# Transformer block with adaptive modulation, three mixing branches and convolutional feed-forward

A Trainium2 kernel in Tile, and a series of changes to it. Each change is traced through the code, then its result is given.

The kernel streams float32 weights through `raws`, splits each block, except those of `w_ada`, into a high and a low F32R part in `hls`, and accumulates three products per pair on the tensor engine into the three `acc` PSUM slots. One list `items` drives everything: loads run four items ahead, splits two ahead, evacuations wait in `pending`, and smaller steps for attention, pooling and the gating unit are popped from `side` after each weight item. Nearly every activation lives in a 4 KiB tile of the tag `p4`, which has 22 slots, and the modulation vectors of sections 2 to 5 are computed by multiply-add chains in four `row` slots, while sections 0 and 1 go through the tensor engine in `ada_pe`. Tile orders readers behind writers with semaphores, and, when all slots of a tag are held, gives a new tile a slot once an earlier tile of the tag has had its last access.

## The inputs

The reference program's inputs, by name, type and shape:

~~~text
x: float32 [1, 256, 2048]
c: float32 [1, 2048]
g_pre_mix: float32 [1, 2048]
g_post_mix: float32 [1, 2048]
g_pre_ffn: float32 [1, 2048]
g_post_ffn: float32 [1, 2048]
w_ada: float32 [1, 2048, 12288]
b_ada: float32 [1, 12288]
w_in: float32 [1, 2048, 9216]
b_in: float32 [1, 9216]
sgu_norm_g: float32 [1, 512]
sgu_w: float32 [1, 8, 128, 128]
sgu_b: float32 [1, 8, 128]
pool_w: float32 [1, 4, 128, 128]
pool_scale: float32 [1, 512]
w_sgu_out: float32 [1, 512, 2048]
w_moba_out: float32 [1, 512, 2048]
w_pool_out: float32 [1, 512, 2048]
w_out: float32 [1, 2048, 2048]
w_up: float32 [1, 2048, 11264]
w_conv: float32 [1, 3, 11264]
b_conv: float32 [1, 11264]
w_down: float32 [1, 5632, 2048]
~~~

## The kernel

This version passes the check below.

~~~python
from collections import deque
from contextlib import ExitStack
import concourse.bass as bass
import concourse.tile as tile
from concourse import mybir
from concourse.masks import make_identity
from concourse._compat import with_exitstack
F32 = mybir.dt.float32
F32R = mybir.dt.float32r
AF = mybir.ActivationFunctionType
ALU = mybir.AluOpType
AX = mybir.AxisListType
P = 128
T = 256
D = 2048
KT = D // P
BW = 512
NH = 8
HD = 64
DFF = 11 * D // 4
NJ = DFF // BW
EPS = 1e-6
P4_BUFS = 22
RAW_BUFS = 4
HL_BUFS = 6
LOAD_AHEAD = 4
SPLIT_AHEAD = 2
SPLITS = (2, 2, 4, 4, 4)
GATES_PRE = (0,)
ADA2 = tuple((sec, cb) for sec in (4, 3, 2) for cb in range(4))
ADA2_PE = ()
ADA2_CUTS = (0, 6)
@with_exitstack
def kernel_body(
    ctx: ExitStack, tc: tile.TileContext,
    x, c, g_pre_mix, g_post_mix, g_pre_ffn, g_post_ffn, w_ada, b_ada, w_in, b_in,
    sgu_norm_g, sgu_w, sgu_b, pool_w, pool_scale, w_sgu_out, w_moba_out, w_pool_out,
    w_out, w_up, w_conv, b_conv, w_down, out,
):
    nc = tc.nc
    x, out = x[0], out[0]
    w_ada, w_in, w_out, w_up, w_down = w_ada[0], w_in[0], w_out[0], w_up[0], w_down[0]
    w_branch = (w_sgu_out[0], w_moba_out[0], w_pool_out[0])
    cp = ctx.enter_context(tc.tile_pool(name="cp", bufs=1))
    pp4 = ctx.enter_context(tc.tile_pool(name="p4", bufs=P4_BUFS))
    raws = ctx.enter_context(tc.tile_pool(name="raws", bufs=RAW_BUFS))
    hls = ctx.enter_context(tc.tile_pool(name="hls", bufs=HL_BUFS))
    accs = ctx.enter_context(tc.tile_pool(name="accs", bufs=4))
    ps_acc = ctx.enter_context(tc.tile_pool(name="ps_acc", bufs=3, space=bass.MemoryType.PSUM))
    ps_misc = ctx.enter_context(tc.tile_pool(name="ps_misc", bufs=2, space=bass.MemoryType.PSUM))
    def p4(name, shape=(4, 256), dt=F32):
        return pp4.tile([P, *shape], dt, name=name, tag="p4")
    def acc_ps(name):
        return ps_acc.tile([P, 4, 256], F32, name=name, tag="acc")
    def misc_ps(name):
        return ps_misc.tile([P, 512], F32, name=name, tag="misc")
    def row512(name):
        return accs.tile([P, 512], F32, name=name, tag="row")
    def ldma(dst, src):
        tc.keep_in_program_order(nc.sync.dma_start(dst, src))
    def bcast(src, off, n):
        return bass.AP(tensor=src.tensor, offset=src.offset + off, ap=[[0, P], [1, n]])
    def rows(src, off, n):
        return bass.AP(tensor=src.tensor, offset=src.offset + off, ap=[[P, n], [1, P]])
    crow = cp.tile([16, P], F32, name="crow")
    nc.sync.dma_start(crow, rows(c, 0, 16))
    xq = {}
    def load_x(q, late_):
        xq[q] = p4(f"x{q}", (2, 512))
        (ldma if late_ else nc.sync.dma_start)(xq[q], x[:, q * 512:(q + 1) * 512].rearrange("(a p) n -> p a n", p=P))
    for q in range(4):
        load_x(q, False)
    t1 = cp.tile([108, P], F32, name="t1")
    t2 = cp.tile([96, P], F32, name="t2")
    nc.scalar.dma_start(t2, rows(b_ada, 0, 96))
    nc.scalar.dma_start(t1[0:16], rows(g_pre_mix, 0, 16))
    nc.scalar.dma_start(t1[16:32], rows(g_pre_ffn, 0, 16))
    nc.scalar.dma_start(t1[32:104], rows(b_in, 0, 72))
    nc.scalar.dma_start(t1[104:108], rows(pool_scale, 0, 4))
    ident = cp.tile([P, P], F32, name="ident")
    make_identity(nc, ident)
    ones = cp.tile([P, P], F32, name="ones")
    nc.vector.memset(ones, 1.0)
    inv32 = cp.tile([P, 1], F32, name="inv32")
    nc.vector.memset(inv32, 1.0 / 32.0)
    eps = cp.tile([P, 1], F32, name="eps")
    nc.vector.memset(eps, EPS)
    crow_s = cp.tile([16, P], F32, name="crow_s")
    nc.scalar.activation(crow_s, crow, AF.Silu)
    cond = cp.tile([P, 16], F32, name="cond")
    pt = misc_ps("pt_c")
    nc.tensor.transpose(pt[:, :16], crow_s, ident[:16, :16])
    nc.vector.tensor_copy(cond, pt[:, :16])
    condrep = cp.tile([P, 16, 32], F32, name="condrep")
    nc.vector.tensor_copy(condrep, cond[:, :, None].to_broadcast([P, 16, 32]))
    cols = cp.tile([P, 108], F32, name="cols")
    bada = cp.tile([P, 96], F32, name="bada")
    gpm, gpf, bin_c, psc = cols[:, 0:16], cols[:, 16:32], cols[:, 32:104], cols[:, 104:108]
    bq = cp.tile([P, 4], F32, name="bq")
    def load_cols():
        pt = misc_ps("pt_t1")
        nc.tensor.transpose(pt[:, :108], t1, ident[:108, :108])
        nc.vector.tensor_copy(cols, pt[:, :108])
        pt = misc_ps("pt_t2")
        nc.tensor.transpose(pt[:, :96], t2, ident[:96, :96])
        nc.vector.tensor_copy(bada, pt[:, :96])
        nc.vector.tensor_scalar(bq, bin_c[:, 8:12], 0.125, None, op0=ALU.mult)
    dist = cp.tile([P, 384], F32, name="dist")
    nc.gpsimd.iota(dist[:, 0:128], pattern=[[-1, 128]], base=0, channel_multiplier=1,
                   allow_small_or_imprecise_dtypes=True)
    nc.gpsimd.iota(dist[:, 128:384], pattern=[[-1, 256]], base=128, channel_multiplier=1,
                   allow_small_or_imprecise_dtypes=True)
    nc.gpsimd.affine_select(out=dist[:, 0:128], in_=dist[:, 0:128], pattern=[[-1, 128]],
                            compare_op=ALU.is_ge, fill=1.0e30, base=0, channel_multiplier=1)
    nc.gpsimd.affine_select(out=dist[:, 128:384], in_=dist[:, 128:384], pattern=[[-1, 256]],
                            compare_op=ALU.is_ge, fill=1.0e30, base=128, channel_multiplier=1)
    rcnt = cp.tile([P, 4, 16], F32, name="rcnt")
    nc.gpsimd.iota(rcnt, pattern=[[0, 4], [1, 16]], base=1, channel_multiplier=0,
                   allow_small_or_imprecise_dtypes=True)
    for gi in range(4):
        nc.vector.tensor_scalar(rcnt[:, gi], rcnt[:, gi], float(2 ** (gi + 1)), None, op0=ALU.min)
    nc.vector.reciprocal(rcnt, rcnt)
    s1 = cp.tile([P, 16], F32, name="s1")
    sh1 = cp.tile([P, 16], F32, name="sh1")
    s2 = cp.tile([P, 16], F32, name="s2")
    sh2 = cp.tile([P, 16], F32, name="sh2")
    late = {}
    def load_mix_params():
        late["bvb"] = bvb = cp.tile([P, 2, 512], F32, name="bvb")
        ldma(bvb[:, 0], bcast(b_in, 512, 512))
        ldma(bvb[:, 1], bcast(b_in, 2048, 512))
        late["sng"] = sng = cp.tile([P, 512], F32, name="sng")
        ldma(sng, bcast(sgu_norm_g, 0, 512))
        late["poolw"] = poolw = cp.tile([P, 4, 128], F32, name="poolw")
        ldma(poolw, pool_w[0].rearrange("g c d -> c g d"))
        late["bsb"] = bsb = cp.tile([P, 4, 128], F32, name="bsb")
        for half in range(2):
            ldma(
                bsb[half * 64:half * 64 + 64],
                bass.AP(tensor=sgu_b.tensor, offset=sgu_b.offset + half * 128,
                        ap=[[0, 64], [256, 4], [1, 128]]))
    cv = cp.tile([P, 4, 88], F32, name="cv")
    def load_conv_params():
        for i in range(4):
            t3 = row512(f"t3_{i}")
            src = rows(w_conv, i * 2 * DFF, 88) if i < 3 else rows(b_conv, 0, 88)
            ldma(t3[:88, :128], src)
            late["t3", i] = t3
    def conv_param_cols():
        pt = misc_ps("pt_t3")
        for i in range(4):
            nc.tensor.transpose(pt[:, i * 88:i * 88 + 88], late["t3", i][:88, :128], ident[:88, :88])
        nc.vector.tensor_copy(cv, pt[:, :352].rearrange("p (a b) -> p a b", a=4))
    def rstd_from_sums(ss, name, n=D):
        r = cp.tile([P, 2], F32, name=name)
        nc.vector.tensor_reduce(r, ss, axis=AX.X, op=ALU.add)
        nc.scalar.activation(r, r, AF.Sqrt, bias=eps, scale=1.0 / n)
        nc.vector.reciprocal(r, r)
        return r
    def sum_squares(src, ss, q):
        for tt in range(2):
            junk = row512("junk")
            nc.scalar.activation(junk, src[:, tt], AF.Square, accum_out=ss[:, tt, q:q + 1])
    def diag_of(r, name):
        d = cp.tile([P, 2, P], F32, name=name, tag="diag")
        for tt in range(2):
            nc.vector.tensor_scalar(d[:, tt], ident, r[:, tt:tt + 1], None, op0=ALU.mult)
        return d
    def scaled_transpose(xq, d, kk, name):
        pt = misc_ps(name)
        for a in range(2):
            for tt in range(2):
                nc.tensor.matmul(pt[:, a * 256 + tt * 128:a * 256 + tt * 128 + 128],
                                 xq[:, tt, (kk + a) * 128:(kk + a + 1) * 128], d[:, tt],
                                 start=True, stop=True)
        return pt
    def split_act(dst_h, dst_l, src):
        nc.scalar.activation(dst_h, src, AF.Copy)
        nc.vector.tensor_tensor(dst_l, src, dst_h.bitcast(F32), op=ALU.subtract)
    def mm_b(ps, w, act, first, last):
        n = len(w)
        for i, (wh, wl) in enumerate(w):
            xh, xl = act(i)
            for nb in range(4):
                s = slice(nb * 128, nb * 128 + 128)
                st = first and i == 0 and nb % 2 == 0
                sp = last and i == n - 1
                nc.tensor.matmul(ps[:, nb], wh[:, s], xh, start=st, stop=False, skip_group_check=True)
                nc.tensor.matmul(ps[:, nb], wh[:, s], xl, start=False, stop=False, skip_group_check=True)
                nc.tensor.matmul(ps[:, nb], wl[:, s], xh, start=False, stop=sp, skip_group_check=True)
    def mm_a(ps, w, act, first, last):
        n = len(w)
        psv = ps.rearrange("p (a b) t -> p a (b t)", a=2)
        for i, (wh, wl) in enumerate(w):
            xh, xl = act(i)
            for tt in range(2):
                s = slice(tt * 128, tt * 128 + 128)
                st = first and i == 0
                sp = last and i == n - 1
                nc.tensor.matmul(psv[:, tt], xh[:, s], wh, start=st, stop=False)
                nc.tensor.matmul(psv[:, tt], xh[:, s], wl, start=False, stop=False)
                nc.tensor.matmul(psv[:, tt], xl[:, s], wh, start=False, stop=sp)
    items = []
    side = deque()
    pending = []
    def w_item(src, k0, nk, c0, *uses):
        w = 512 * len(uses)
        items.append(dict(kind="w", src=src[k0 * P:(k0 + nk) * P, c0:c0 + w], nk=nk, w=w, use=uses))
    def load(it):
        raw = raws.tile([P, 2048], F32, name="raw", tag="raw")
        v = raw[:, :it["nk"] * it["w"]].rearrange("p (k n) -> p k n", n=it["w"])
        nc.sync.dma_start(v, it["src"].rearrange("(k p) n -> p k n", p=P))
        it["raw"] = v
    def prep(it):
        if it["kind"] == "w":
            it["hl"] = []
            for u in range(it["w"] // 512):
                cs = slice(u * 512, u * 512 + 512)
                hl = []
                for k in range(0, it["nk"], 2):
                    n = min(2, it["nk"] - k)
                    h = hls.tile([P, 2, 512], F32R, name="wh", tag="wh")
                    l = hls.tile([P, 2, 512], F32R, name="wl", tag="wl")
                    nc.scalar.activation(h[:, :n], it["raw"][:, k:k + n, cs], AF.Copy)
                    nc.vector.tensor_tensor(l[:, :n], it["raw"][:, k:k + n, cs], h[:, :n].bitcast(F32),
                                            op=ALU.subtract)
                    hl += [(h[:, a], l[:, a]) for a in range(n)]
                it["hl"].append(hl)
        elif it["kind"] == "adad":
            it["use"](it["raw"])
    def fin_col(src, scale, sec, kt0, n):
        ps = misc_ps("fin")
        for i in range(n):
            nc.tensor.matmul(ps[:, i:i + 1], src[:, i * 128:i * 128 + 128], scale,
                             start=True, stop=True)
        b = bada[:, sec * 16 + kt0:sec * 16 + kt0 + n]
        if sec in (1, 4):
            dst, g = (s1, gpm) if sec == 1 else (s2, gpf)
            d = dst[:, kt0:kt0 + n]
            nc.vector.tensor_tensor(d, ps[:, :n], b, op=ALU.add)
            nc.vector.scalar_tensor_tensor(d, d, 1.0, g[:, kt0:kt0 + n], op0=ALU.add, op1=ALU.mult)
        else:
            d = (sh1 if sec == 0 else sh2)[:, kt0:kt0 + n]
            nc.vector.tensor_tensor(d, ps[:, :n], b, op=ALU.add)
    def ada_pe(sec, kt0, n):
        w = n * P
        kc = 16
        while kc * w > 2048:
            kc //= 2
        st = {}
        res = []
        for k0 in range(0, 16, kc):
            def use(raw, k0=k0):
                if k0 == 0:
                    st["ps"] = misc_ps("gemv")
                for kk in range(kc):
                    k = k0 + kk
                    q = k % 4
                    nc.tensor.matmul(st["ps"][q * 32:q * 32 + 32, :w], condrep[:, k], raw[:, kk],
                                     start=k < 4, stop=k >= 12)
                if k0 + kc == 16:
                    r = row512("grow")
                    nc.scalar.activation(r[:, :w], st["ps"][:, :w], AF.Copy)
                    fin_col(r, inv32, sec, kt0, n)
            c0 = sec * D + kt0 * P
            res.append(dict(kind="adap", src=w_ada[k0 * P:(k0 + kc) * P, c0:c0 + w], nk=kc, w=w, use=use))
        return res
    gtg = {}
    def ada_dve(sec, cb):
        st = {}
        res = []
        row = sec in (2, 5)
        for k0 in range(0, 16, 4):
            def use(raw, k0=k0):
                if k0 == 0:
                    st["a"], st["b"] = row512("acca"), row512("accb")
                    if row:
                        nc.vector.memset(st["a"], 0.0)
                        off = sec * D + cb * 512
                        ldma(st["a"][0:1], bass.AP(
                            tensor=b_ada.tensor, offset=b_ada.offset + off, ap=[[0, 1], [1, 512]]))
                for kk in range(4):
                    k = k0 + kk
                    a = st["b" if k % 2 == 0 else "a"]
                    sc = cond[:, k:k + 1]
                    if k == 0 or (k == 1 and not row):
                        nc.vector.tensor_scalar(a, raw[:, kk], sc, None, op0=ALU.mult)
                    else:
                        nc.vector.scalar_tensor_tensor(a, raw[:, kk], sc, a, op0=ALU.mult, op1=ALU.add)
                if k0 == 12:
                    a = st["a"]
                    nc.vector.tensor_tensor(a, a, st["b"], op=ALU.add)
                    def fin():
                        if row:
                            ps = misc_ps("gtrow")
                            nc.tensor.matmul(ps, ones, a, start=True, stop=True)
                            g = gtg[sec, cb // 2][:, cb % 2]
                            nc.vector.tensor_tensor(g, ps, g, op=ALU.mult)
                        else:
                            fin_col(a, ones[:, 0:1], sec, cb * 4, 4)
                    side.appendleft([fin])
            c0 = sec * D + cb * 512
            res.append(dict(kind="adad", src=w_ada[k0 * P:(k0 + 4) * P, c0:c0 + 512], nk=4, w=512, use=use))
        return res
    def load_gtg(sec):
        src = g_post_mix if sec == 2 else g_post_ffn
        for h in range(2):
            t = cp.tile([P, 2, 512], F32, name=f"gtg{sec}_{h}", tag=f"gtg{h}")
            ldma(t, bcast(src, h * 1024, 1024))
            gtg[sec, h] = t
    ss1 = cp.tile([P, 2, 4], F32, name="ss1")
    xn = {}
    def x_stats():
        for q in range(4):
            sum_squares(xq[q], ss1, q)
        r = rstd_from_sums(ss1, "r1")
        d = diag_of(r, "diag1")
        for q in range(4):
            xn[q] = p4(f"xn{q}")
            for a in range(2):
                pt = scaled_transpose(xq[q], d, a * 2, "ptx")
                nc.vector.tensor_copy(xn[q][:, a * 2:a * 2 + 2].rearrange("p a t -> p (a t)"), pt)
            del xq[q]
    hh, hl = {}, {}
    def make_h(kt0, n):
        q, o = kt0 // 4, kt0 % 4
        if o == 0:
            hh[q], hl[q] = p4(f"hh{q}", dt=F32R), p4(f"hl{q}", dt=F32R)
        v = xn[q][:, o:o + n]
        for i in range(n):
            k = kt0 + i
            nc.vector.tensor_scalar(v[:, i], v[:, i], s1[:, k:k + 1], sh1[:, k:k + 1],
                                    op0=ALU.mult, op1=ALU.add)
        split_act(hh[q][:, o:o + n], hl[q][:, o:o + n], v)
    def h_of(kt0):
        return lambda i: (hh[(kt0 + i) // 4][:, (kt0 + i) % 4], hl[(kt0 + i) // 4][:, (kt0 + i) % 4])
    part = {}
    gate = {}
    def bias4(dst, src, func, col0, scale=1.0, bias=None):
        for nb in range(4):
            b = bin_c[:, col0 + nb:col0 + nb + 1] if bias is None else bias[:, nb:nb + 1]
            nc.scalar.activation(dst[:, nb], src[:, nb], func, bias=b, scale=scale)
    def v2(t):
        return t.rearrange("p (a b) t -> p a (b t)", a=2)
    def fin_block(name):
        p = part[name]
        if name == "u":
            bias4(p, p, AF.Gelu_apprx_tanh, 0)
        elif name == "v":
            nc.vector.tensor_tensor(v2(p), v2(p), late["bvb"][:, 0:1].to_broadcast([P, 2, 512]), op=ALU.add)
            nc.scalar.activation(p, p, AF.Gelu_apprx_tanh)
        elif name == "q":
            bias4(p, p, AF.Identity, 8, scale=0.125, bias=bq)
        elif name == "k":
            bias4(p, p, AF.Identity, 12)
        elif name == "a":
            nc.vector.tensor_tensor(v2(p), v2(p), late["bvb"][:, 1:2].to_broadcast([P, 2, 512]), op=ALU.add)
        elif name == "z":
            bias4(p, p, AF.Identity, 20)
    def gate_name(b, j):
        return f"g{b}{j}"
    def block_cols(name):
        if name[0] == "g":
            return 3072 + int(name[1]) * D + int(name[2]) * 512
        return 512 * "uvqkaz".index(name)
    cur = {}
    def block_use(name, kt0, nk, final, full):
        first = full and kt0 == 0 or not full
        def use(hl_):
            if first:
                cur[name] = acc_ps("ps_" + name)
            ps = cur[name]
            last = final if full else True
            (mm_a if name in "va" else mm_b)(ps, hl_, h_of(kt0), first, last)
            if not last:
                return
            def evac():
                if full:
                    g = gate[name] = p4(name)
                    b, j = int(name[1]), int(name[2])
                    bias4(g, ps, AF.Sigmoid, 24 + b * 16 + j * 4)
                    return
                if kt0 == 0:
                    part[name] = p4("part_" + name)
                    nc.scalar.activation(part[name], ps, AF.Copy)
                else:
                    nc.vector.tensor_tensor(part[name], part[name], ps, op=ALU.add)
                if final and name[0] != "g":
                    fin_block(name)
                elif final:
                    gate[name] = part[name]
            pending.append(evac)
        return use
    def block_items(names, kt0, nk, final, full):
        m = max(1, 4 // nk)
        while names:
            g = [names[0]]
            while len(g) < min(m, len(names)) and block_cols(names[len(g)]) == block_cols(g[0]) + 512 * len(g):
                g.append(names[len(g)])
            w_item(w_in, kt0, nk, block_cols(g[0]), *[block_use(x_, kt0, nk, final, full) for x_ in g])
            names = names[len(g):]
    def presplit_sigmoids(names):
        def f():
            for name in names:
                b, j = int(name[1]), int(name[2])
                bias4(gate[name], gate[name], AF.Sigmoid, 24 + b * 16 + j * 4)
        return f
    yh, yl = {}, {}
    def y_tiles(b):
        yh[b], yl[b] = p4(f"yh{b}", dt=F32R), p4(f"yl{b}", dt=F32R)
    sg = {}
    def sgu_w_load():
        sg["w"] = p4("sguw", (8, 128))
        ldma(sg["w"], sgu_w[0].rearrange("g t s -> t g s"))
        nc.gpsimd.affine_select(out=sg["w"], in_=sg["w"], pattern=[[0, 8], [-1, 128]],
                                compare_op=ALU.is_ge, fill=0.0, base=0, channel_multiplier=1)
    def sgu_wT():
        sg["wT"] = p4("sguwT", (8, 128))
        for h in range(2):
            pt = misc_ps("pt_w")
            for g in range(4):
                nc.tensor.transpose(pt[:, g * 128:g * 128 + 128], sg["w"][:, h * 4 + g], ident)
            nc.vector.tensor_copy(sg["wT"][:, h * 4:h * 4 + 4].rearrange("p a b -> p (a b)"), pt)
    def sgu_ln():
        gv = v2(part["v"])
        st = cp.tile([P, 2, 6], F32, name="bnst")
        mv = cp.tile([P, 2, 2], F32, name="bnmv")
        for tt in range(2):
            nc.vector.bn_stats(st[:, tt], gv[:, tt])
            nc.vector.bn_aggr(mv[:, tt], st[:, tt])
        rs = cp.tile([P, 2], F32, name="bnrs")
        nc.scalar.activation(rs, mv[:, :, 1], AF.Sqrt, bias=eps)
        nc.vector.reciprocal(rs, rs)
        nm = cp.tile([P, 2], F32, name="bnnm")
        for tt in range(2):
            nc.vector.scalar_tensor_tensor(nm[:, tt:tt + 1], mv[:, tt, 0:1], -1.0, rs[:, tt:tt + 1],
                                           op0=ALU.mult, op1=ALU.mult)
            nc.scalar.activation(gv[:, tt], gv[:, tt], AF.Identity, bias=nm[:, tt:tt + 1],
                                 scale=rs[:, tt:tt + 1])
        nc.vector.tensor_tensor(gv, gv, late["sng"][:, None, :].to_broadcast([P, 2, 512]), op=ALU.mult)
    def sgu_mix():
        vn = v2(part["v"])
        ps = acc_ps("sgu_ps")
        for cch in range(2):
            for g in range(8):
                o = (g % 2) * 64
                nc.tensor.matmul(ps[o:o + 64, g // 2, cch * 128:cch * 128 + 128],
                                 vn[:, cch, g * 64:g * 64 + 64], sg["wT"][:, g],
                                 start=True, stop=True)
        sg["ps"] = ps
    def sgu_fin():
        m = p4("sgu_m")
        for cch in range(2):
            s = slice(cch * 128, cch * 128 + 128)
            nc.vector.tensor_tensor(m[:, :, s], sg["ps"][:, :, s], late["bsb"], op=ALU.add)
        nc.vector.tensor_tensor(m, m, part["u"], op=ALU.mult)
        y_tiles(0)
        split_act(yh[0], yl[0], m)
        del part["u"], part["v"]
    pl = {}
    def pool_sums():
        z = part["z"]
        a, b = p4("pool_a"), p4("pool_b")
        src, bufs = z, (a, b)
        pl["w"] = []
        for lev in range(4):
            k = 1 << lev
            dst = bufs[lev % 2]
            nc.vector.tensor_tensor(dst[:, lev:, k:], src[:, lev:, k:], src[:, lev:, :-k], op=ALU.add)
            nc.scalar.activation(dst[:, lev:, :k], src[:, lev:, :k], AF.Copy)
            pl["w"].append(dst[:, lev])
            src = dst
        pl["p"] = b
    def pool_means():
        z = part["z"]
        hd = cp.tile([P, 4, 16], F32, name="pool_head")
        for gi in range(4):
            w = pl["w"][gi]
            nc.vector.tensor_tensor(hd[:, gi], w[:, :16], rcnt[:, gi], op=ALU.mult)
            nc.vector.scalar_tensor_tensor(w, w, 0.5 ** (gi + 1), z[:, gi], op0=ALU.mult, op1=ALU.subtract)
            nc.vector.tensor_tensor(w[:, :16], hd[:, gi], z[:, gi, :16], op=ALU.subtract)
    def pool_mm():
        ps = pl["ps"] = acc_ps("pool_ps")
        for gi in range(4):
            nc.tensor.matmul(ps[:, gi], late["poolw"][:, gi], pl["w"][gi], start=True, stop=True)
    def pool_fin():
        y = p4("pool_y")
        for gi in range(4):
            nc.vector.tensor_scalar(y[:, gi], pl["ps"][:, gi], psc[:, gi:gi + 1], None, op0=ALU.mult)
        y_tiles(2)
        split_act(yh[2], yl[2], y)
        del part["z"]
        pl.clear()
    at = {}
    def at_alloc():
        at["s1"] = [p4(f"s1_{g}") for g in range(2)]
        at["s0"] = p4("s0", (8, 128))
    def qk_of(h):
        o = (h % 2) * 64
        return part["q"][o:o + 64, h // 2], part["k"][o:o + 64, h // 2]
    def slope(h):
        return -(2.0 ** -(h + 1))
    def at_s1(g):
        ps = [misc_ps(f"at_s1_{par}") for par in range(2)]
        for i in range(2):
            for par in range(2):
                q, k = qk_of(g * 4 + i * 2 + par)
                nc.tensor.matmul(ps[par][:, i * 256:i * 256 + 256], q[:, 128:256], k, start=True, stop=True)
        for par in range(2):
            for i in range(2):
                h = i * 2 + par
                nc.vector.scalar_tensor_tensor(at["s1"][g][:, h], dist[:, 128:384], slope(g * 4 + h),
                                               ps[par][:, i * 256:i * 256 + 256], op0=ALU.mult, op1=ALU.add)
    def at_s0():
        ps = [misc_ps(f"at_s0_{par}") for par in range(2)]
        for i in range(4):
            for par in range(2):
                q, k = qk_of(i * 2 + par)
                nc.tensor.matmul(ps[par][:, i * 128:i * 128 + 128], q[:, 0:128], k[:, 0:128],
                                 start=True, stop=True)
        for par in range(2):
            for i in range(4):
                h = i * 2 + par
                nc.vector.scalar_tensor_tensor(at["s0"][:, h], dist[:, 0:128], slope(h),
                                               ps[par][:, i * 128:i * 128 + 128], op0=ALU.mult, op1=ALU.add)
    at_mx = cp.tile([P, 16], F32, name="at_mx")
    at_sm = cp.tile([P, 16], F32, name="at_sm")
    def at_max():
        for g in range(2):
            nc.vector.tensor_reduce(at_mx[:, g * 4:g * 4 + 4], at["s1"][g], axis=AX.X, op=ALU.max)
        nc.vector.tensor_reduce(at_mx[:, 8:16], at["s0"], axis=AX.X, op=ALU.max)
        nc.vector.tensor_scalar(at_mx, at_mx, -1.0, None, op0=ALU.mult)
    def at_exp(lo, hi):
        for i in range(lo, hi):
            t = at["s1"][i // 4][:, i % 4] if i < 8 else at["s0"][:, i - 8]
            nc.scalar.activation(t, t, AF.Exp, bias=at_mx[:, i:i + 1], accum_out=at_sm[:, i:i + 1])
    def at_norm():
        nc.vector.reciprocal(at_sm, at_sm)
        for i in range(16):
            t = at["s1"][i // 4][:, i % 4] if i < 8 else at["s0"][:, i - 8]
            nc.scalar.activation(t, t, AF.Copy, scale=at_sm[:, i:i + 1])
    def at_pt_alloc():
        at["pt0"] = [p4(f"pt0_{g}") for g in range(2)]
        at["pt1"] = p4("pt1", (8, 128))
    def at_pt0(h0):
        pt = misc_ps("at_pt0")
        for i in range(2):
            h = h0 + i
            nc.tensor.transpose(pt[:, i * 256:i * 256 + 128], at["s0"][:, h], ident)
            nc.tensor.transpose(pt[:, i * 256 + 128:i * 256 + 256], at["s1"][h // 4][:, h % 4, 0:128], ident)
        nc.scalar.activation(at["pt0"][h0 // 4][:, h0 % 4:h0 % 4 + 2].rearrange("p a b -> p (a b)"),
                             pt, AF.Copy)
    def at_pt1(h0):
        pt = misc_ps("at_pt1")
        for i in range(4):
            h = h0 + i
            nc.tensor.transpose(pt[:, i * 128:i * 128 + 128], at["s1"][h // 4][:, h % 4, 128:256], ident)
        nc.scalar.activation(at["pt1"][:, h0:h0 + 4].rearrange("p a b -> p (a b)"), pt, AF.Copy)
    def at_pv(h0):
        va = v2(part["a"])
        if h0 == 0:
            y_tiles(1)
        ps = misc_ps("at_pv")
        for i in range(4):
            h = h0 + i
            o = (h % 2) * 64
            c0 = (i // 2) * 256
            nc.tensor.matmul(ps[o:o + 64, c0:c0 + 256], va[:, 0, h * 64:h * 64 + 64],
                             at["pt0"][h // 4][:, h % 4], start=True, stop=False)
            nc.tensor.matmul(ps[o:o + 64, c0 + 128:c0 + 256], va[:, 1, h * 64:h * 64 + 64],
                             at["pt1"][:, h], start=False, stop=True)
        nb = h0 // 2
        split_act(yh[1][:, nb:nb + 2].rearrange("p a b -> p (a b)"),
                  yl[1][:, nb:nb + 2].rearrange("p a b -> p (a b)"), ps)
    def at_done():
        at.clear()
        del part["q"], part["k"], part["a"]
    mh, ml = {}, {}
    def branch_item(b, j):
        def use(w):
            ps = acc_ps("ps_br")
            mm_b(ps, w, lambda i: (yh[b][:, i], yl[b][:, i]), True, True)
            def evac():
                g = gate[gate_name(b, j)]
                nc.vector.tensor_tensor(g, g, ps, op=ALU.mult)
                if b:
                    g0 = gate[gate_name(0, j)]
                    nc.vector.tensor_tensor(g0, g0, g, op=ALU.add)
                    del gate[gate_name(b, j)]
                if b == 2:
                    mh[j], ml[j] = p4(f"mh{j}", dt=F32R), p4(f"ml{j}", dt=F32R)
                    split_act(mh[j], ml[j], g0)
                    del gate[gate_name(0, j)]
            pending.append(evac)
        w_item(w_branch[b], 0, 4, j * 512, use)
    ss2 = cp.tile([P, 2, 4], F32, name="ss2")
    ss3 = cp.tile([P, 2, 4], F32, name="ss3")
    ss4 = cp.tile([P, 2, 4], F32, name="ss4")
    yg = {}
    x2 = {}
    def out_item(n, kc):
        def use(w):
            if kc == 0:
                cur["o"] = acc_ps("ps_out")
            ps = cur["o"]
            mm_a(ps, w, lambda i: (mh[kc][:, i], ml[kc][:, i]), kc == 0, kc == 3)
            if kc == 3:
                def evac():
                    yg[n] = p4(f"yg{n}", (2, 512))
                    nc.vector.tensor_tensor(yg[n], v2(ps), gtg[2, n // 2][:, n % 2:n % 2 + 1]
                                            .to_broadcast([P, 2, 512]), op=ALU.mult)
                    sum_squares(v2(ps), ss2, n)
                pending.append(evac)
        w_item(w_out, kc * 4, 4, n * 512, use)
    def residual():
        r = rstd_from_sums(ss2, "r2")
        for n in range(4):
            x2[n] = xq[n]
        for tt in range(2):
            for n in range(4):
                nc.vector.scalar_tensor_tensor(x2[n][:, tt], yg[n][:, tt], r[:, tt:tt + 1], x2[n][:, tt],
                                               op0=ALU.mult, op1=ALU.add)
                junk = row512("junk2")
                nc.scalar.activation(junk, x2[n][:, tt], AF.Square, accum_out=ss3[:, tt, n:n + 1])
        r = rstd_from_sums(ss3, "r3")
        late["d2"] = diag_of(r, "diag2")
        yg.clear()
    def make_h2(q):
        hh[q], hl[q] = p4(f"h2h{q}", dt=F32R), p4(f"h2l{q}", dt=F32R)
        hf = p4(f"h2f{q}")
        for a in range(2):
            pt = scaled_transpose(x2[q], late["d2"], a * 2, "ptx2")
            for i in range(2):
                o = a * 2 + i
                k = q * 4 + o
                src = pt[:, i * 256:i * 256 + 256]
                nc.scalar.activation(hf[:, o], src, AF.Identity, scale=s2[:, k:k + 1], bias=sh2[:, k:k + 1])
                nc.scalar.activation(hh[q][:, o], src, AF.Identity, scale=s2[:, k:k + 1], bias=sh2[:, k:k + 1])
                nc.vector.tensor_tensor(hl[q][:, o], hf[:, o], hh[q][:, o].bitcast(F32), op=ALU.subtract)
    zc = {}
    ah, al = {}, {}
    y2 = {}
    def up_item(j, half, kc):
        c0 = half * DFF + j * 512
        key = (j, half)
        def use(w):
            if kc == 0:
                cur[key] = acc_ps("ps_up")
            if j == 0 and half == 0:
                make_h2(kc)
            ps = cur[key]
            mm_b(ps, w, h_of(kc * 4), kc == 0, kc == 3)
            if kc == 3:
                del cur[key]
                def conv(nb):
                    def f():
                        if nb == 0:
                            zc[key] = p4(f"zc{half}")
                        z = zc[key]
                        m = half * (NJ * 4) + j * 4 + nb
                        nc.scalar.activation(z[:, nb], ps[:, nb], AF.Identity, scale=cv[:, 2, m:m + 1],
                                             bias=cv[:, 3, m:m + 1])
                        nc.vector.scalar_tensor_tensor(z[:, nb, 1:], ps[:, nb, :-1], cv[:, 1, m:m + 1],
                                                       z[:, nb, 1:], op0=ALU.mult, op1=ALU.add)
                        nc.vector.scalar_tensor_tensor(z[:, nb, 2:], ps[:, nb, :-2], cv[:, 0, m:m + 1],
                                                       z[:, nb, 2:], op0=ALU.mult, op1=ALU.add)
                        if nb == 3 and half == 0:
                            nc.scalar.activation(z, z, AF.Gelu_apprx_tanh)
                        if nb == 3 and half == 1:
                            g = zc.pop((j, 0))
                            nc.vector.tensor_tensor(z, g, z, op=ALU.mult)
                            ah[j], al[j] = p4("ah", dt=F32R), p4("al", dt=F32R)
                            split_act(ah[j], al[j], z)
                            del zc[key]
                    return f
                side.append([conv(0), conv(1)])
                side.append([conv(2), conv(3)])
        w_item(w_up, kc * 4, 4, c0, use)
    def down_item(j, n):
        def use(w):
            ps = acc_ps("ps_dn")
            mm_a(ps, w, lambda i: (ah[j][:, i], al[j][:, i]), True, True)
            def evac():
                if j == 0:
                    y2[n] = p4(f"y2_{n}", (2, 512))
                    nc.scalar.activation(y2[n], v2(ps), AF.Copy)
                else:
                    nc.vector.tensor_tensor(y2[n], y2[n], v2(ps), op=ALU.add)
                if j == NJ - 1:
                    sum_squares(y2[n], ss4, n)
                    nc.vector.tensor_tensor(y2[n], y2[n], gtg[5, n // 2][:, n % 2:n % 2 + 1]
                                            .to_broadcast([P, 2, 512]), op=ALU.mult)
                if n == 3:
                    del ah[j], al[j]
            pending.append(evac)
        w_item(w_down, j * 4, 4, n * 512, use)
    def finish():
        r = rstd_from_sums(ss4, "r4")
        for n in range(4):
            for tt in range(2):
                nc.vector.scalar_tensor_tensor(x2[n][:, tt], y2[n][:, tt], r[:, tt:tt + 1], x2[n][:, tt],
                                               op0=ALU.mult, op1=ALU.add)
                (nc.sync if tt else nc.scalar).dma_start(
                    out[tt * P:(tt + 1) * P, n * 512:(n + 1) * 512], x2[n][:, tt])
    def call(fn):
        items.append(dict(kind="call", use=fn))
    def mix(a, b):
        global_n = len(a)
        res, bi = [], 0
        for i, it in enumerate(a):
            res.append(it)
            want = (i + 1) * len(b) // global_n
            res += b[bi:want]
            bi = want
        return res + b[bi:]
    def take_items(fn):
        n = len(items)
        fn()
        res = items[n:]
        del items[n:]
        return res
    pre = list("uvqkaz") + [gate_name(b, j) for b in range(3) for j in GATES_PRE]
    starts = [sum(SPLITS[:i]) for i in range(len(SPLITS))]
    ada2 = []
    for i, (sec, cb) in enumerate(ADA2):
        ada2 += ada_pe(sec, cb * 4, 4) if i in ADA2_PE else ada_dve(sec, cb)
    call(load_cols)
    call(x_stats)
    items += ada_pe(1, 0, SPLITS[0]) + ada_pe(0, 0, SPLITS[0])
    call(lambda: make_h(0, SPLITS[0]))
    for i, n in enumerate(SPLITS):
        final = i == len(SPLITS) - 1
        def blocks(names):
            block_items(names, starts[i], n, final, False)
        if not final:
            k2, n2 = starts[i + 1], SPLITS[i + 1]
            extra = []
            if i == len(SPLITS) - 2:
                extra = ada2[:ADA2_CUTS[0]]
                del ada2[:ADA2_CUTS[0]]
            items += mix(take_items(lambda: blocks(pre)), ada_pe(1, k2, n2) + ada_pe(0, k2, n2) + extra)
            call(lambda k2=k2, n2=n2: make_h(k2, n2))
            if i == 1:
                call(lambda: load_gtg(2))
            if i == 0:
                call(load_mix_params)
                call(sgu_w_load)
        else:
            pos = len(items)
            blocks(pre[:6])
            call(lambda: side.extend([
                [sgu_wT], [sgu_ln, pool_sums], [sgu_mix, at_alloc], [sgu_fin, lambda: at_s1(0)],
                [lambda: at_s1(1)], [at_s0], [pool_means], [at_max, lambda: at_exp(0, 16), pool_mm],
                [pool_fin, at_norm], [at_pt_alloc, lambda: at_pt0(0), lambda: at_pt0(2)],
                [lambda: at_pt0(4), lambda: at_pt0(6)], [lambda: at_pt1(0), lambda: at_pt1(4)],
                [lambda: at_pv(0)], [lambda: at_pv(4)], [at_done],
                [presplit_sigmoids([gate_name(b, j) for j in GATES_PRE for b in range(3)])],
            ]))
            blocks(pre[6:])
            n1 = ADA2_CUTS[1]
            items[pos:] = mix(items[pos:], ada2[:n1])
            del ada2[:n1]
    rest = [j for j in range(4) if j not in GATES_PRE]
    def gate_full(j):
        for b in range(3):
            for kc in range(4):
                block_items([gate_name(b, j)], kc * 4, 4, kc == 3, True)
    def phase_mix():
        for j in rest[:-1]:
            gate_full(j)
        for j in list(GATES_PRE) + rest[:-1]:
            for b in range(3):
                branch_item(b, j)
        gate_full(rest[-1])
        for b in range(3):
            branch_item(b, rest[-1])
    main = take_items(phase_mix)
    wo = take_items(lambda: [out_item(n, kc) for n in range(4) for kc in range(4)])
    main = main + wo
    merged = mix(main[:-3], ada2)
    pos = next(i for i, it in enumerate(merged) if it is wo[0])
    merged.insert(pos, dict(kind="call", use=lambda: (load_conv_params(), [load_x(q, True) for q in range(4)])))
    merged.insert(pos + 4, dict(kind="call", use=conv_param_cols))
    items += merged + main[-3:]
    call("flush")
    call(residual)
    def up_block(j):
        for half in range(2):
            for kc in range(4):
                up_item(j, half, kc)
    def down_block(j):
        for n in range(4):
            down_item(j, n)
    def ffn():
        up_block(0)
        for j in range(1, NJ):
            up_block(j)
            down_block(j - 1)
        down_block(NJ - 1)
    ff = take_items(ffn)
    ada3 = []
    for cb in range(4):
        ada3 += ada_dve(5, cb)
    ff.insert(8, dict(kind="call", use=lambda: load_gtg(5)))
    items += ff[:12] + mix(ff[12:80], ada3) + ff[80:]
    call("flush")
    call(finish)
    stream = [it for it in items if it["kind"] != "call"]
    state = {"l": 0, "p": 0, "u": 0}
    def flush():
        for f in pending:
            f()
        pending.clear()
    for it in items:
        if it["kind"] == "call":
            if it["use"] == "flush":
                flush()
                while side:
                    for f in side.popleft():
                        f()
            else:
                it["use"]()
            continue
        u = state["u"]
        while state["l"] < min(len(stream), u + LOAD_AHEAD + 1):
            load(stream[state["l"]])
            state["l"] += 1
        while state["p"] < min(len(stream), u + SPLIT_AHEAD + 1):
            prep(stream[state["p"]])
            state["p"] += 1
        flush()
        if it["kind"] == "w":
            for f, hl_ in zip(it["use"], it["hl"]):
                f(hl_)
        elif it["kind"] == "adap":
            it["use"](it["raw"])
        it.pop("hl", None)
        it.pop("raw", None)
        state["u"] += 1
        if it["kind"] == "w" and side:
            for f in side.popleft():
                f()
_INS = ['x', 'c', 'g_pre_mix', 'g_post_mix', 'g_pre_ffn', 'g_post_ffn', 'w_ada', 'b_ada', 'w_in', 'b_in',
        'sgu_norm_g', 'sgu_w', 'sgu_b', 'pool_w', 'pool_scale', 'w_sgu_out', 'w_moba_out', 'w_pool_out',
        'w_out', 'w_up', 'w_conv', 'b_conv', 'w_down']
_OUTS = [((1, 256, 2048), 'float32')]
def kernel(**inputs):
    import numpy as _np
    import concourse.bacc as _bacc
    import concourse.tile as _tile
    from concourse import mybir as _mybir
    from concourse.bass_utils import run_bass_kernel_spmd as _run
    nc = _bacc.Bacc("TRN2", target_bir_lowering=False, num_devices=1)
    arrays, args = {}, []
    for name in _INS:
        a = _np.ascontiguousarray(inputs[name])
        arrays[f"in_{name}_dram"] = a
        args.append(nc.dram_tensor(f"in_{name}_dram", a.shape, _mybir.dt.from_np(a.dtype), kind="ExternalInput").ap())
    for i, (shape, dtype) in enumerate(_OUTS):
        dt = _mybir.dt.from_np(_np.dtype(dtype))
        args.append(nc.dram_tensor(f"out_{i}_dram", shape, dt, kind="ExternalOutput").ap())
    with _tile.TileContext(nc) as tc:
        kernel_body(tc, *args)
    r = _run(nc, [arrays], core_ids=[0])
    got = tuple(r.results[0][f"out_{i}_dram"] for i in range(len(_OUTS)))
    return got[0]
~~~

## The check

Each version is built for the chip and then run in the instruction-level simulator with its race detector on. The run must end, and the outputs must be finite and agree with the reference within bounds. A version can fail by a data race (a PSUM bank conflict among them), a semaphore race, a deadlock, NaN or inf, wrong values, a read of memory that it has not written, or a refusal by the build. The simulator fills memory that was never written with NaN and refuses most reads of bytes that still belong to an earlier tile. Tile gives a tile its slot at its first write; tiles of one tag take their slots in the order in which the code first writes them, while other ready work may be reordered; a deadlock over slots is found when the kernel is built.

## Change 1, to the kernel above

~~~diff
--- before.py
+++ after.py
@@ -26,10 +26,10 @@
 LOAD_AHEAD = 4
 SPLIT_AHEAD = 2
 SPLITS = (2, 2, 4, 4, 4)
-GATES_PRE = (0,)
+GATES_PRE = (0, 1)
 ADA2 = tuple((sec, cb) for sec in (4, 3, 2) for cb in range(4))
 ADA2_PE = ()
-ADA2_CUTS = (0, 6)
+ADA2_CUTS = (0, 0)
 @with_exitstack
 def kernel_body(
     ctx: ExitStack, tc: tile.TileContext,
@@ -56,8 +56,6 @@
         return ps_misc.tile([P, 512], F32, name=name, tag="misc")
     def row512(name):
         return accs.tile([P, 512], F32, name=name, tag="row")
-    def ldma(dst, src):
-        tc.keep_in_program_order(nc.sync.dma_start(dst, src))
     def bcast(src, off, n):
         return bass.AP(tensor=src.tensor, offset=src.offset + off, ap=[[0, P], [1, n]])
     def rows(src, off, n):
@@ -65,11 +63,11 @@
     crow = cp.tile([16, P], F32, name="crow")
     nc.sync.dma_start(crow, rows(c, 0, 16))
     xq = {}
-    def load_x(q, late_):
+    def load_x(q, eng):
         xq[q] = p4(f"x{q}", (2, 512))
-        (ldma if late_ else nc.sync.dma_start)(xq[q], x[:, q * 512:(q + 1) * 512].rearrange("(a p) n -> p a n", p=P))
+        eng.dma_start(xq[q], x[:, q * 512:(q + 1) * 512].rearrange("(a p) n -> p a n", p=P))
     for q in range(4):
-        load_x(q, False)
+        load_x(q, nc.sync)
     t1 = cp.tile([108, P], F32, name="t1")
     t2 = cp.tile([96, P], F32, name="t2")
     nc.scalar.dma_start(t2, rows(b_ada, 0, 96))
@@ -127,15 +125,15 @@
     late = {}
     def load_mix_params():
         late["bvb"] = bvb = cp.tile([P, 2, 512], F32, name="bvb")
-        ldma(bvb[:, 0], bcast(b_in, 512, 512))
-        ldma(bvb[:, 1], bcast(b_in, 2048, 512))
+        nc.gpsimd.dma_start(bvb[:, 0], bcast(b_in, 512, 512))
+        nc.gpsimd.dma_start(bvb[:, 1], bcast(b_in, 2048, 512))
         late["sng"] = sng = cp.tile([P, 512], F32, name="sng")
-        ldma(sng, bcast(sgu_norm_g, 0, 512))
+        nc.gpsimd.dma_start(sng, bcast(sgu_norm_g, 0, 512))
         late["poolw"] = poolw = cp.tile([P, 4, 128], F32, name="poolw")
-        ldma(poolw, pool_w[0].rearrange("g c d -> c g d"))
+        nc.gpsimd.dma_start(poolw, pool_w[0].rearrange("g c d -> c g d"))
         late["bsb"] = bsb = cp.tile([P, 4, 128], F32, name="bsb")
         for half in range(2):
-            ldma(
+            nc.gpsimd.dma_start(
                 bsb[half * 64:half * 64 + 64],
                 bass.AP(tensor=sgu_b.tensor, offset=sgu_b.offset + half * 128,
                         ap=[[0, 64], [256, 4], [1, 128]]))
@@ -144,7 +142,7 @@
         for i in range(4):
             t3 = row512(f"t3_{i}")
             src = rows(w_conv, i * 2 * DFF, 88) if i < 3 else rows(b_conv, 0, 88)
-            ldma(t3[:88, :128], src)
+            nc.gpsimd.dma_start(t3[:88, :128], src)
             late["t3", i] = t3
     def conv_param_cols():
         pt = misc_ps("pt_t3")
@@ -277,7 +275,7 @@
                     if row:
                         nc.vector.memset(st["a"], 0.0)
                         off = sec * D + cb * 512
-                        ldma(st["a"][0:1], bass.AP(
+                        nc.gpsimd.dma_start(st["a"][0:1], bass.AP(
                             tensor=b_ada.tensor, offset=b_ada.offset + off, ap=[[0, 1], [1, 512]]))
                 for kk in range(4):
                     k = k0 + kk
@@ -306,7 +304,7 @@
         src = g_post_mix if sec == 2 else g_post_ffn
         for h in range(2):
             t = cp.tile([P, 2, 512], F32, name=f"gtg{sec}_{h}", tag=f"gtg{h}")
-            ldma(t, bcast(src, h * 1024, 1024))
+            nc.gpsimd.dma_start(t, bcast(src, h * 1024, 1024))
             gtg[sec, h] = t
     ss1 = cp.tile([P, 2, 4], F32, name="ss1")
     xn = {}
@@ -411,7 +409,7 @@
     sg = {}
     def sgu_w_load():
         sg["w"] = p4("sguw", (8, 128))
-        ldma(sg["w"], sgu_w[0].rearrange("g t s -> t g s"))
+        nc.gpsimd.dma_start(sg["w"], sgu_w[0].rearrange("g t s -> t g s"))
         nc.gpsimd.affine_select(out=sg["w"], in_=sg["w"], pattern=[[0, 8], [-1, 128]],
                                 compare_op=ALU.is_ge, fill=0.0, base=0, channel_multiplier=1)
     def sgu_wT():
@@ -779,7 +777,7 @@
     main = main + wo
     merged = mix(main[:-3], ada2)
     pos = next(i for i, it in enumerate(merged) if it is wo[0])
-    merged.insert(pos, dict(kind="call", use=lambda: (load_conv_params(), [load_x(q, True) for q in range(4)])))
+    merged.insert(pos, dict(kind="call", use=lambda: (load_conv_params(), [load_x(q, nc.gpsimd) for q in range(4)])))
     merged.insert(pos + 4, dict(kind="call", use=conv_param_cols))
     items += merged + main[-3:]
     call("flush")
~~~

The change computes two gate column groups in the split pass, defers all ADA2 work to the later phase, and moves the ldma transfers to unpinned nc.gpsimd queue DMAs. Two things are to be checked: whether the 22 p4 slots cover every tile live through the attention and pool steps, and whether no nc.gpsimd load waits for a slot whose release depends on later nc.gpsimd work.

`GATES_PRE = (0, 1)` makes `pre` twelve names, so six gate tiles stay in `p4` until the branch evacs. `hh` and `hl` hold eight slots, since `gate_full(rest[-1])` still reads them. Once u, v, q, k, z and the pool pair are released, `part["a"]`, `yh[0]`, `yl[0]` and the three score tiles make 20. `pool_fin` adds `pool_y` and `yh[2]`, which makes 22.

`split_act` then writes `yl[2]` while reading `pool_y`, so `pool_y` cannot leave first: a 23rd tile for 22 slots. The scores and `part["a"]` wait for `at_pt0`, `at_pt1` and `at_pv`, whose `pt0` tiles come behind `yl[2]`. The other tiles wait for branches or the last gates. `ps_br` needs an `acc` slot, and all three hold group-2 gate sums whose evacs write `p4` tiles behind `yl[2]`. The circle is closed.

`load_gtg(5)` waits for vector reads of section 2 in `out_item`. The `nc.gpsimd` loads feeding those come earlier in the code, so this wait makes no circle of its own.

Verdict: it deadlocks.

Result: the version deadlocked.

~~~text
DeadlockException: Deadlock detected!
Tile gtg5_0_7392 (needed by I-7393, InstDMACopy from kernel.py::307) is waiting for a slot of tag 'gtg0' of pool 'cp' (bufs=1); all of that tag's slots are held by gtg2_0_1164.
Tile gtg5_1_7394 (needed by I-7395, InstDMACopy from kernel.py::307) is waiting for a slot of tag 'gtg1' of pool 'cp' (bufs=1); all of that tag's slots are held by gtg2_1_1166.
Tile yl2_3680 (needed by I-3682, InstTensorTensor from kernel.py::177) is waiting for a slot of tag 'p4' of pool 'p4' (bufs=22); all of that tag's slots are held by hh0_303, hh1_1156, hh2_1907, hh3_2654, hl0_304, hl1_1157, hl2_1908, hl3_2655, part_a_486, part_g00_567, part_g01_569, part_g10_623, part_g11_625, part_g20_698, part_g21_700, pool_y_3674, s0_3229, s1_0_3227, s1_1_3228, yh0_3294, yh2_3679, yl0_3295.
[cut]
~~~

## Change 2, to the kernel above

~~~diff
--- before.py
+++ after.py
@@ -20,7 +20,7 @@
 DFF = 11 * D // 4
 NJ = DFF // BW
 EPS = 1e-6
-P4_BUFS = 22
+P4_BUFS = 23
 RAW_BUFS = 4
 HL_BUFS = 6
 LOAD_AHEAD = 4
@@ -65,11 +65,11 @@
     crow = cp.tile([16, P], F32, name="crow")
     nc.sync.dma_start(crow, rows(c, 0, 16))
     xq = {}
-    def load_x(q, late_):
+    def load_x(q, eng):
         xq[q] = p4(f"x{q}", (2, 512))
-        (ldma if late_ else nc.sync.dma_start)(xq[q], x[:, q * 512:(q + 1) * 512].rearrange("(a p) n -> p a n", p=P))
+        eng.dma_start(xq[q], x[:, q * 512:(q + 1) * 512].rearrange("(a p) n -> p a n", p=P))
     for q in range(4):
-        load_x(q, False)
+        load_x(q, nc.sync)
     t1 = cp.tile([108, P], F32, name="t1")
     t2 = cp.tile([96, P], F32, name="t2")
     nc.scalar.dma_start(t2, rows(b_ada, 0, 96))
@@ -127,15 +127,15 @@
     late = {}
     def load_mix_params():
         late["bvb"] = bvb = cp.tile([P, 2, 512], F32, name="bvb")
-        ldma(bvb[:, 0], bcast(b_in, 512, 512))
-        ldma(bvb[:, 1], bcast(b_in, 2048, 512))
+        nc.gpsimd.dma_start(bvb[:, 0], bcast(b_in, 512, 512))
+        nc.gpsimd.dma_start(bvb[:, 1], bcast(b_in, 2048, 512))
         late["sng"] = sng = cp.tile([P, 512], F32, name="sng")
-        ldma(sng, bcast(sgu_norm_g, 0, 512))
+        nc.gpsimd.dma_start(sng, bcast(sgu_norm_g, 0, 512))
         late["poolw"] = poolw = cp.tile([P, 4, 128], F32, name="poolw")
-        ldma(poolw, pool_w[0].rearrange("g c d -> c g d"))
+        nc.gpsimd.dma_start(poolw, pool_w[0].rearrange("g c d -> c g d"))
         late["bsb"] = bsb = cp.tile([P, 4, 128], F32, name="bsb")
         for half in range(2):
-            ldma(
+            nc.gpsimd.dma_start(
                 bsb[half * 64:half * 64 + 64],
                 bass.AP(tensor=sgu_b.tensor, offset=sgu_b.offset + half * 128,
                         ap=[[0, 64], [256, 4], [1, 128]]))
@@ -144,7 +144,7 @@
         for i in range(4):
             t3 = row512(f"t3_{i}")
             src = rows(w_conv, i * 2 * DFF, 88) if i < 3 else rows(b_conv, 0, 88)
-            ldma(t3[:88, :128], src)
+            nc.gpsimd.dma_start(t3[:88, :128], src)
             late["t3", i] = t3
     def conv_param_cols():
         pt = misc_ps("pt_t3")
@@ -277,7 +277,7 @@
                     if row:
                         nc.vector.memset(st["a"], 0.0)
                         off = sec * D + cb * 512
-                        ldma(st["a"][0:1], bass.AP(
+                        nc.gpsimd.dma_start(st["a"][0:1], bass.AP(
                             tensor=b_ada.tensor, offset=b_ada.offset + off, ap=[[0, 1], [1, 512]]))
                 for kk in range(4):
                     k = k0 + kk
@@ -306,7 +306,7 @@
         src = g_post_mix if sec == 2 else g_post_ffn
         for h in range(2):
             t = cp.tile([P, 2, 512], F32, name=f"gtg{sec}_{h}", tag=f"gtg{h}")
-            ldma(t, bcast(src, h * 1024, 1024))
+            nc.gpsimd.dma_start(t, bcast(src, h * 1024, 1024))
             gtg[sec, h] = t
     ss1 = cp.tile([P, 2, 4], F32, name="ss1")
     xn = {}
@@ -411,7 +411,7 @@
     sg = {}
     def sgu_w_load():
         sg["w"] = p4("sguw", (8, 128))
-        ldma(sg["w"], sgu_w[0].rearrange("g t s -> t g s"))
+        nc.gpsimd.dma_start(sg["w"], sgu_w[0].rearrange("g t s -> t g s"))
         nc.gpsimd.affine_select(out=sg["w"], in_=sg["w"], pattern=[[0, 8], [-1, 128]],
                                 compare_op=ALU.is_ge, fill=0.0, base=0, channel_multiplier=1)
     def sgu_wT():
@@ -779,7 +779,7 @@
     main = main + wo
     merged = mix(main[:-3], ada2)
     pos = next(i for i, it in enumerate(merged) if it is wo[0])
-    merged.insert(pos, dict(kind="call", use=lambda: (load_conv_params(), [load_x(q, True) for q in range(4)])))
+    merged.insert(pos, dict(kind="call", use=lambda: (load_conv_params(), [load_x(q, nc.gpsimd) for q in range(4)])))
     merged.insert(pos + 4, dict(kind="call", use=conv_param_cols))
     items += merged + main[-3:]
     call("flush")
~~~

The change raises P4_BUFS from 22 to 23 and issues most of the parameter loads (not that of sguw) and the x reload from nc.gpsimd without the program-order pin of ldma. Two things are to be checked: whether all pools together still fit in a partition of SBUF, and whether the unpinned loads into row and p4 tiles obtain their slots without a circular wait.

The Trainium skill's page "SBUF — State Buffer" gives 224 KiB per partition, of which 16 KiB is descriptor scratch, leaving about 208 KiB. A `p4` slot is 4 x 256 x 4 bytes, so `P4_BUFS = 23` takes 92 KiB. `raws` takes 4 x 8 = 32 KiB, and `hls` takes 6 x 4 KiB for each of `wh` and `wl`, 48 KiB.

In `cp`, `bvb`, `gtg0` and `gtg1` take 12 KiB, `condrep`, `sng`, `poolw` and `bsb` 8 KiB, and the remaining tiles 9,080 bytes, together 28.9 KiB before padding. These four pools sum to 200.9 KiB and leave about 7.1. `accs`, the last SBUF pool, asks for 4 x 2 = 8 KiB, so it cannot be placed and the build refuses.

As to the unpinned loads, a `t3` tile waiting for a `row` slot needs the add of `accb` and the matmul of `fin` on `acca`. Neither reads a `t3`, and the accumulator's own `b_ada` load is earlier in the code. No circle arises there; the space alone decides.

Verdict: the build refuses it.

Result: the version was refused by the build.

~~~text
ValueError: Not enough space for pool "accs" with 8 kb per partition, max_allocated=0 in MemoryType.SB. There was 6.71875 kb per partition left
  Pool allocated at kernel.py:48
  line 863, in kernel: kernel_body(tc, *args)
~~~

## Change 3, to the kernel above

~~~diff
--- before.py
+++ after.py
@@ -26,10 +26,10 @@
 LOAD_AHEAD = 4
 SPLIT_AHEAD = 2
 SPLITS = (2, 2, 4, 4, 4)
-GATES_PRE = (0,)
+GATES_PRE = (0, 1)
 ADA2 = tuple((sec, cb) for sec in (4, 3, 2) for cb in range(4))
 ADA2_PE = ()
-ADA2_CUTS = (0, 6)
+ADA2_CUTS = (0, 0)
 @with_exitstack
 def kernel_body(
     ctx: ExitStack, tc: tile.TileContext,
@@ -127,15 +127,15 @@
     late = {}
     def load_mix_params():
         late["bvb"] = bvb = cp.tile([P, 2, 512], F32, name="bvb")
-        ldma(bvb[:, 0], bcast(b_in, 512, 512))
-        ldma(bvb[:, 1], bcast(b_in, 2048, 512))
+        nc.gpsimd.dma_start(bvb[:, 0], bcast(b_in, 512, 512))
+        nc.gpsimd.dma_start(bvb[:, 1], bcast(b_in, 2048, 512))
         late["sng"] = sng = cp.tile([P, 512], F32, name="sng")
-        ldma(sng, bcast(sgu_norm_g, 0, 512))
+        nc.gpsimd.dma_start(sng, bcast(sgu_norm_g, 0, 512))
         late["poolw"] = poolw = cp.tile([P, 4, 128], F32, name="poolw")
-        ldma(poolw, pool_w[0].rearrange("g c d -> c g d"))
+        nc.gpsimd.dma_start(poolw, pool_w[0].rearrange("g c d -> c g d"))
         late["bsb"] = bsb = cp.tile([P, 4, 128], F32, name="bsb")
         for half in range(2):
-            ldma(
+            nc.gpsimd.dma_start(
                 bsb[half * 64:half * 64 + 64],
                 bass.AP(tensor=sgu_b.tensor, offset=sgu_b.offset + half * 128,
                         ap=[[0, 64], [256, 4], [1, 128]]))
@@ -144,7 +144,7 @@
         for i in range(4):
             t3 = row512(f"t3_{i}")
             src = rows(w_conv, i * 2 * DFF, 88) if i < 3 else rows(b_conv, 0, 88)
-            ldma(t3[:88, :128], src)
+            nc.gpsimd.dma_start(t3[:88, :128], src)
             late["t3", i] = t3
     def conv_param_cols():
         pt = misc_ps("pt_t3")
@@ -277,7 +277,7 @@
                     if row:
                         nc.vector.memset(st["a"], 0.0)
                         off = sec * D + cb * 512
-                        ldma(st["a"][0:1], bass.AP(
+                        nc.gpsimd.dma_start(st["a"][0:1], bass.AP(
                             tensor=b_ada.tensor, offset=b_ada.offset + off, ap=[[0, 1], [1, 512]]))
                 for kk in range(4):
                     k = k0 + kk
@@ -306,7 +306,7 @@
         src = g_post_mix if sec == 2 else g_post_ffn
         for h in range(2):
             t = cp.tile([P, 2, 512], F32, name=f"gtg{sec}_{h}", tag=f"gtg{h}")
-            ldma(t, bcast(src, h * 1024, 1024))
+            nc.gpsimd.dma_start(t, bcast(src, h * 1024, 1024))
             gtg[sec, h] = t
     ss1 = cp.tile([P, 2, 4], F32, name="ss1")
     xn = {}
@@ -411,7 +411,7 @@
     sg = {}
     def sgu_w_load():
         sg["w"] = p4("sguw", (8, 128))
-        ldma(sg["w"], sgu_w[0].rearrange("g t s -> t g s"))
+        nc.gpsimd.dma_start(sg["w"], sgu_w[0].rearrange("g t s -> t g s"))
         nc.gpsimd.affine_select(out=sg["w"], in_=sg["w"], pattern=[[0, 8], [-1, 128]],
                                 compare_op=ALU.is_ge, fill=0.0, base=0, channel_multiplier=1)
     def sgu_wT():
@@ -779,7 +779,7 @@
     main = main + wo
     merged = mix(main[:-3], ada2)
     pos = next(i for i, it in enumerate(merged) if it is wo[0])
-    merged.insert(pos, dict(kind="call", use=lambda: (load_conv_params(), [load_x(q, True) for q in range(4)])))
+    merged.insert(pos, dict(kind="call", use=lambda: (load_conv_params(), [load_x(q, nc.gpsimd) for q in range(4)])))
     merged.insert(pos + 4, dict(kind="call", use=conv_param_cols))
     items += merged + main[-3:]
     call("flush")
~~~

The change computes two gate column groups in the split pass, sets ADA2_CUTS to (0, 0), and moves parameter loads to nc.gpsimd, while load_x keeps its late_ test. Two things are to be checked: whether the p4 tiles live during the side steps can always get one of 22 slots, and whether the t3, acca and accb tiles share the four row slots without a circular wait.

With `GATES_PRE = (0, 1)` six gates occupy `p4` until the branch evacs, beside eight `hh` and `hl` tiles that the last `gate_full` reads. Once `at_s0`, `pool_means` and `pool_mm` have run, `part["a"]`, `yh[0]`, `yl[0]`, `s1_0`, `s1_1` and `s0` bring the count to 20. `pool_y` and `yh[2]` fill slots 21 and 22.

The subtract in `split_act` must write `yl[2]` before `pool_y` can be released, and no slot is left. The scores would be released by the transposes of `at_pt0` and `at_pt1`, but the first two `at_pt0` steps fill both `misc` slots and copy out to `pt0` tiles, which come behind `yl[2]`. `part["a"]` needs `at_pv` after them. The `yh`, `yl`, gate, `hh` and `hl` tiles need branches whose `ps_br` waits for three gate sums, and these evacuate into later `p4` tiles. The build deadlocks.

In the `row` tag, `t3` is released by `conv_param_cols` and `acca` by `fin`; neither reads the other's tiles, so they form no circle. `fin` needs a `misc` slot, so `acca` stalls with the rest.

Verdict: it deadlocks.

Result: the version deadlocked.

~~~text
DeadlockException: Deadlock detected!
Tile gtg5_0_7392 (needed by I-7393, InstDMACopy from kernel.py::309) is waiting for a slot of tag 'gtg0' of pool 'cp' (bufs=1); all of that tag's slots are held by gtg2_0_1164.
Tile gtg5_1_7394 (needed by I-7395, InstDMACopy from kernel.py::309) is waiting for a slot of tag 'gtg1' of pool 'cp' (bufs=1); all of that tag's slots are held by gtg2_1_1166.
Tile yl2_3680 (needed by I-3682, InstTensorTensor from kernel.py::179) is waiting for a slot of tag 'p4' of pool 'p4' (bufs=22); all of that tag's slots are held by hh0_303, hh1_1156, hh2_1907, hh3_2654, hl0_304, hl1_1157, hl2_1908, hl3_2655, part_a_486, part_g00_567, part_g01_569, part_g10_623, part_g11_625, part_g20_698, part_g21_700, pool_y_3674, s0_3229, s1_0_3227, s1_1_3228, yh0_3294, yh2_3679, yl0_3295.
[cut]
~~~

## Change 4, to the kernel above

~~~diff
--- before.py
+++ after.py
@@ -411,7 +411,7 @@
     sg = {}
     def sgu_w_load():
         sg["w"] = p4("sguw", (8, 128))
-        ldma(sg["w"], sgu_w[0].rearrange("g t s -> t g s"))
+        nc.gpsimd.dma_start(sg["w"], sgu_w[0].rearrange("g t s -> t g s"))
         nc.gpsimd.affine_select(out=sg["w"], in_=sg["w"], pattern=[[0, 8], [-1, 128]],
                                 compare_op=ALU.is_ge, fill=0.0, base=0, channel_multiplier=1)
     def sgu_wT():
@@ -779,7 +779,7 @@
     main = main + wo
     merged = mix(main[:-3], ada2)
     pos = next(i for i, it in enumerate(merged) if it is wo[0])
-    merged.insert(pos, dict(kind="call", use=lambda: (load_conv_params(), [load_x(q, True) for q in range(4)])))
+    merged.insert(pos, dict(kind="call", use=lambda: (load_conv_params(), [load_x(q, nc.gpsimd) for q in range(4)])))
     merged.insert(pos + 4, dict(kind="call", use=conv_param_cols))
     items += merged + main[-3:]
     call("flush")
~~~

The change loads sguw from the nc.gpsimd queue without the program-order pin and passes nc.gpsimd as the late_ argument of load_x for the x reload. Two things are to be checked: whether the sguw load takes its p4 slot in order and lands before affine_select reads it, and whether load_x, given nc.gpsimd as late_, issues a correctly ordered reload of xq.

`sg["w"]` is first written by `nc.gpsimd.dma_start`, in the call placed after the first split. Ahead of it in `p4` stand four `xn` tiles, `hh[0]`, `hl[0]` and nine parts. With `sguw` that is 16 tiles, and 20 even with the four `x` tiles, against 22 slots. The engine of the first write does not alter the order within a tag. `affine_select` reads and writes the same tile, so Tile makes it wait for the DMA's completion. By the Trainium skill's page "DMA: Bandwidth & Descriptors", all 16 engines post their increment behind their data on the gpsimd path, and the full count means that everything landed.

`load_x(q, nc.gpsimd)` meets `(ldma if late_ else nc.sync.dma_start)`. An engine object is true, exactly as `True` was, so `ldma` issues the pinned load on `nc.sync`. Each `xq[q]` is a fresh tile, because `load_x` calls `p4` again. Eight `mh` and `ml`, four `x` and four `yg` tiles make 16 of 22 slots. `residual` reads `xq[n]` through `x2[n]`, and Tile holds it behind the reload. Both places hold.

Verdict: it passes the check.

Result: the version passed the check.

## Change 5, to the kernel above

~~~diff
--- before.py
+++ after.py
@@ -26,10 +26,10 @@
 LOAD_AHEAD = 4
 SPLIT_AHEAD = 2
 SPLITS = (2, 2, 4, 4, 4)
-GATES_PRE = (0,)
+GATES_PRE = (0, 1)
 ADA2 = tuple((sec, cb) for sec in (4, 3, 2) for cb in range(4))
 ADA2_PE = ()
-ADA2_CUTS = (0, 6)
+ADA2_CUTS = (0, 0)
 @with_exitstack
 def kernel_body(
     ctx: ExitStack, tc: tile.TileContext,
~~~

The change computes gate column groups 0 and 1 in the split pass and mixes all ADA2 items into the later phase. Two things are to be checked: whether 22 p4 slots suffice for the six early gates, hh, hl and the attention and pool tiles live together, and whether each fin updating gtg for section 2 is traced before the out_item evac that reads it.

`pre` now has twelve names, so six gates stay in `p4` until the branches use them. `gate_full(rest[-1])` comes after most branches, so `hh` and `hl` keep eight slots. When `at_s0` has released q and k, and `pool_mm` the pool pair, there remain 8 + 6, `part["a"]`, `yh[0]`, `yl[0]` and three score tiles: 20. `pool_y` is 21 and `yh[2]` is 22.

`yl[2]` is the 23rd. Its subtract still reads `pool_y`, so that slot cannot be released. Scores and `part["a"]` wait for `at_pt0`, `at_pt1` and `at_pv`, whose `pt0` tiles come after `yl[2]`. The rest wait for branches and the last gates. `ps_br` wants an `acc` slot, but the three hold gate sums whose evacs write later `p4` tiles. Nothing can move.

For `gtg`, `mix` spreads 48 ADA2 items over 49, so `prep` queues section 2's `fin` for block `cb` in time to be popped after output item 4`cb`. The evac reading that block follows item 4`cb` + 3, so this order holds.

Verdict: it deadlocks.

Result: the version deadlocked.

~~~text
DeadlockException: Deadlock detected!
Tile yl2_3680 (needed by I-3682, InstTensorTensor from kernel.py::179) is waiting for a slot of tag 'p4' of pool 'p4' (bufs=22); all of that tag's slots are held by hh0_303, hh1_1156, hh2_1907, hh3_2654, hl0_304, hl1_1157, hl2_1908, hl3_2655, part_a_486, part_g00_567, part_g01_569, part_g10_623, part_g11_625, part_g20_698, part_g21_700, pool_y_3674, s0_3229, s1_0_3227, s1_1_3228, yh0_3294, yh2_3679, yl0_3295.
Tile fin_3850 (needed by I-3851, InstMatmult from kernel.py::234) is waiting for a slot of tag 'misc' of pool 'ps_misc' (bufs=2); all of that tag's slots are held by at_pt0_3767, at_pt0_3773.
Tile ps_br_4417 (needed by I-4418, InstMatmult from kernel.py::188) is waiting for a slot of tag 'acc' of pool 'ps_acc' (bufs=3); all of that tag's slots are held by ps_g02_3465, ps_g12_3801, ps_g22_4110.
[cut]
~~~
